# Modulated two-layer transformer trunk with sparse attention, differential attention and gated FFNs

A Trainium2 kernel in Tile, and a series of changes to it. Each change is traced through the code, then its result is given.

Two generators, one per 128-row tile of `x`, walk the same six sublayers and the same list of weight steps; the loop over `gens` lets stream 0 run up to `LAG` weight tiles ahead of stream 1. `make_block` loads up to 256 weight rows into a `raw` tile and splits each 128-row part into a high and a low F32R half in a `whl` tile, and `mm` multiplies it with three products per half into a PSUM `acc` tile. Each `yield` follows one `mm`, so attention, norms and transposes are issued between two weight steps. Modulation vectors for the next sublayer are built in the background by the items in `bg`, using `raw`, `aacc` and `tmp` tiles. Tile orders all reads and writes, and a tile whose tag has no free slot waits at its first write until an earlier tile of its tag has been released.

## The inputs

The reference program's inputs, by name, type and shape:

~~~text
x: float32 [1, 256, 1024]
c: float32 [1, 1024]
positions: int32 [1, 256]
ada_w: float32 [2, 1024, 9216]
ada_b: float32 [2, 9216]
pre_norm: float32 [2, 3, 1024]
post_norm: float32 [2, 3, 1024]
ffn_w_gate: float32 [2, 2, 1024, 2752]
ffn_w_up: float32 [2, 2, 1024, 2752]
ffn_w_down: float32 [2, 2, 2752, 1024]
dsa_w_in: float32 [1, 1024, 1736]
dsa_w_out: float32 [1, 1024, 1024]
diff_w_in: float32 [1, 1024, 3072]
diff_w_out: float32 [1, 1024, 1024]
diff_lambda: float32 [1, 4, 64]
diff_subln: float32 [1, 128]
~~~

## The kernel

This version passes the check below.

~~~python
import math
from contextlib import ExitStack
import concourse.bass as bass
import concourse.tile as tile
from concourse import mybir
from concourse._compat import with_exitstack
F32 = mybir.dt.float32
F32R = mybir.dt.float32r
I32 = mybir.dt.int32
AF = mybir.ActivationFunctionType
OP = mybir.AluOpType
AX = mybir.AxisListType
PSUM = bass.MemoryType.PSUM
D = 1024
DFF = 2752
EPS = 1e-6
INV_FREQ = [500000.0 ** (-i / 16.0) for i in range(0, 16, 2)]
NEG = -1e30
LAM_INIT = 0.8 - 0.6 * math.exp(-0.3 * 1)
FFN_CHUNKS = [(0, 1024), (1024, 1024), (2048, 704)]
LAG = 6
WBUFS = 8
AHEAD = 2
RAWBUFS = 3
def bcast_rows(ap, n):
    return bass.AP(tensor=ap.tensor, offset=ap.offset, ap=[[0, 128], [1, n]])
@with_exitstack
def trunk(ctx, tc, x, c, positions, ada_w, ada_b, pre_norm, post_norm, ffn_w_gate, ffn_w_up,
          ffn_w_down, dsa_w_in, dsa_w_out, diff_w_in, diff_w_out, diff_lambda, diff_subln, out):
    nc = tc.nc
    consts = ctx.enter_context(tc.tile_pool(name="consts", bufs=1))
    wpool = ctx.enter_context(tc.tile_pool(name="wpool", bufs=WBUFS))
    rawp = ctx.enter_context(tc.tile_pool(name="rawp", bufs=RAWBUFS))
    actp = ctx.enter_context(tc.tile_pool(name="actp", bufs=1))
    tmpp = ctx.enter_context(tc.tile_pool(name="tmpp", bufs=4))
    small = ctx.enter_context(tc.tile_pool(name="small", bufs=2))
    psum = ctx.enter_context(tc.tile_pool(name="psum", bufs=1, space=PSUM))
    def tmp(name, shape=(128, 1024), dt=F32):
        return tmpp.tile(list(shape), dt, name=name, tag="tmp")
    def acc_tile(name):
        return psum.tile([128, 2, 512], F32, name=name, tag="acc", bufs=3)
    def tr_tile(name):
        return psum.tile([128, 4, 128], F32, name=name, tag="tr", bufs=2)
    def flat(t):
        return t.rearrange("p a b -> p (a b)")
    crow = consts.tile([128, 8], F32, name="crow")
    nc.sync.dma_start(crow, c.rearrange("o (p j) -> (o p) j", j=8))
    X = []
    for t in range(2):
        xt = consts.tile([128, D], F32, name=f"x{t}")
        X.append(xt)
    nc.sync.dma_start(X[0], x[0, 0:128, :])
    nc.sync.dma_start(X[1], x[0, 128:256, :])
    jp = consts.tile([128, 128], I32, name="jp")
    nc.gpsimd.iota(jp, pattern=[[1, 128]], base=0, channel_multiplier=-1)
    ident = consts.tile([128, 128], F32, name="ident")
    nc.vector.tensor_scalar(ident, jp, 0.0, None, op0=OP.is_equal)
    cmask = consts.tile([128, 256], F32, name="cmask")
    nc.vector.memset(cmask[:, 0:128], 0.0)
    nc.vector.tensor_scalar(cmask[:, 128:256], jp, 0.0, NEG, op0=OP.is_gt, op1=OP.mult)
    ones = consts.tile([128, 128], F32, name="ones")
    nc.vector.memset(ones, 1.0)
    onesr = consts.tile([128, 128], F32R, name="onesr")
    nc.vector.tensor_copy(onesr, ones)
    dj = consts.tile([128, 128], F32, name="dj")
    mhalf = consts.tile([128, 8], F32, name="mhalf")
    nc.vector.memset(mhalf, -0.5)
    scond = consts.tile([128, 8], F32, name="scond")
    nc.scalar.activation(scond, crow, AF.Silu)
    cos2 = consts.tile([128, 2, 16], F32, name="cos2")
    sin2 = consts.tile([128, 2, 16], F32, name="sin2")
    lamneg = consts.tile([128, 1], F32, name="lamneg")
    sublnc = consts.tile([128, 1], F32, name="sublnc")
    pnT = consts.tile([128, 48], F32, name="pnT")
    def setup_norms():
        pr = small.tile([48, 128], F32, name="pnrows", bufs=1)
        nc.sync.dma_start(pr, pre_norm.rearrange("l s (k p) -> (l s k) p", p=128))
        ps = tr_tile("ps_pn")
        nc.tensor.transpose(ps[:, 0, 0:48], pr, ident[0:48, 0:48])
        nc.vector.tensor_copy(pnT, ps[:, 0, 0:48])
    def setup_rope():
        pi = small.tile([128, 2], I32, name="pi", bufs=1)
        nc.sync.dma_start(pi, positions.rearrange("o (t p) -> p (o t)", p=128))
        pf = small.tile([128, 2], F32, name="pf", bufs=1)
        nc.vector.tensor_copy(pf, pi)
        invf = small.tile([128, 8], F32, name="invf", bufs=1)
        for i in range(8):
            nc.vector.memset(invf[:, i:i + 1], INV_FREQ[i])
        ang = small.tile([128, 2, 8], F32, name="ang", bufs=1)
        for t in range(2):
            nc.vector.tensor_scalar(ang[:, t, :], invf, pf[:, t:t + 1], None, op0=OP.mult)
        kk = small.tile([128, 2, 8], F32, name="kk", bufs=1)
        magic = 12582912.0
        nc.vector.tensor_scalar(kk, ang, 1.0 / (2 * math.pi), magic, op0=OP.mult, op1=OP.add)
        nc.vector.tensor_scalar(kk, kk, magic, None, op0=OP.subtract)
        c1 = 6.28125
        c2 = math.floor((2 * math.pi - c1) * 2 ** 19) / 2 ** 19
        c3 = 2 * math.pi - c1 - c2
        for cc in (c1, c2, c3):
            nc.vector.scalar_tensor_tensor(ang, kk, -cc, ang, op0=OP.mult, op1=OP.add)
        nc.vector.tensor_scalar(ang, ang, math.pi, -math.pi, op0=OP.min, op1=OP.max)
        an = small.tile([128, 2, 8], F32, name="an", bufs=1)
        nc.vector.tensor_scalar(an, ang, -1.0, None, op0=OP.mult)
        nc.vector.tensor_tensor(an, an, ang, op=OP.max)
        nc.vector.tensor_scalar(an, an, -1.0, math.pi / 2, op0=OP.mult, op1=OP.add)
        nc.scalar.activation(sin2[:, :, 8:16], ang, AF.Sin)
        nc.scalar.activation(cos2[:, :, 0:8], an, AF.Sin)
        nc.vector.tensor_copy(cos2[:, :, 8:16], cos2[:, :, 0:8])
        nc.vector.tensor_scalar(sin2[:, :, 0:8], sin2[:, :, 8:16], -1.0, None, op0=OP.mult)
    def setup_diff():
        lb = small.tile([128, 4, 64], F32, name="lb", bufs=1)
        nc.sync.dma_start(lb.rearrange("p a b -> p (a b)"), bcast_rows(diff_lambda, 256))
        pr = small.tile([128, 2, 64], F32, name="lpr", bufs=1)
        nc.vector.tensor_tensor(pr, lb[:, 0:4:2, :], lb[:, 1:4:2, :], op=OP.mult)
        sm = small.tile([128, 2], F32, name="lsm", bufs=1)
        nc.vector.tensor_reduce(sm, pr, AX.X, OP.add)
        nc.scalar.activation(sm, sm, AF.Exp)
        nc.vector.tensor_tensor(lamneg, sm[:, 1:2], sm[:, 0:1], op=OP.subtract)
        nc.vector.tensor_scalar(lamneg, lamneg, -LAM_INIT, None, op0=OP.add)
        nc.sync.dma_start(sublnc, diff_subln.rearrange("o d -> d o"))
        nc.vector.tensor_scalar(sublnc, sublnc, 1.0 - LAM_INIT, None, op0=OP.mult)
    steps = []
    def add_matrix(w, k_tot, c0, n):
        b = 0
        while b * 256 < k_tot:
            rows = min(256, k_tot - b * 256)
            steps.append((w, b * 256, rows, c0, n))
            b += 1
    def add_ffn(l, s):
        for c0, n in FFN_CHUNKS:
            add_matrix(ffn_w_gate[l, s], D, c0, n)
            add_matrix(ffn_w_up[l, s], D, c0, n)
        add_matrix(ffn_w_down[l, s], DFF, 0, D)
    add_ffn(0, 0)
    add_matrix(dsa_w_in[0], D, 1024, 712)
    add_matrix(dsa_w_in[0], D, 0, 1024)
    add_matrix(dsa_w_out[0], D, 0, 1024)
    add_ffn(0, 1)
    add_ffn(1, 0)
    add_matrix(diff_w_in[0], D, 1024, 1024)
    add_matrix(diff_w_in[0], D, 2048, 1024)
    add_matrix(diff_w_in[0], D, 0, 1024)
    add_matrix(diff_w_out[0], D, 0, 1024)
    add_ffn(1, 1)
    W = {}
    state = {"block": 0, "made": 0}
    def make_block():
        w, k0, rows, c0, n = steps[state["block"]]
        state["block"] += 1
        raw = rawp.tile([128, 2, 1024], F32, name="raw", tag="raw")
        full = rows // 128
        nc.sync.dma_start(raw[:, 0:full, 0:n],
                          w[k0:k0 + full * 128, c0:c0 + n].rearrange("(j p) n -> p j n", p=128))
        rest = rows - full * 128
        if rest:
            nc.sync.dma_start(raw[0:rest, full, 0:n], w[k0 + full * 128:k0 + rows, c0:c0 + n])
        for j in range(full + (1 if rest else 0)):
            r = 128 if j < full else rest
            hl = wpool.tile([128, 2, 1024], F32R, name="whl", tag="whl")
            nc.scalar.copy(hl[0:r, 0, 0:n], raw[0:r, j, 0:n])
            nc.vector.tensor_tensor(hl[0:r, 1, 0:n], raw[0:r, j, 0:n],
                                    hl[0:r, 0, 0:n].bitcast(F32), op=OP.subtract)
            W[state["made"]] = hl
            state["made"] += 1
    def weight(i):
        while state["made"] <= i and state["block"] < len(steps):
            make_block()
        return W[i]
    pos = [0, 0]
    def mm(t, acc, a_hl, k, halves, first, last, rows=128):
        w = weight(pos[t])
        pos[t] += 1
        hi = a_hl[0:rows, 0, k, :]
        lo = a_hl[0:rows, 1, k, :]
        seq = []
        for lhs, part in ((hi, 0), (hi, 1), (lo, 0)):
            c0 = 0
            for hf, n in enumerate(halves):
                seq.append((hf, lhs, w[0:rows, part, c0:c0 + n], n))
                c0 += n
        seen = set()
        for i, (hf, lhs, rhs, n) in enumerate(seq):
            nc.tensor.matmul(acc[:, hf, 0:n], lhs, rhs, start=(first and hf not in seen),
                             stop=(last and i >= len(seq) - len(halves)))
            seen.add(hf)
    MOD = {}
    def ada_load(l, c0, i):
        raw = rawp.tile([128, 2, 1024], F32, name="araw", tag="raw")
        nc.sync.dma_start(raw, ada_w[l, :, c0:c0 + 1024].rearrange("(p j) n -> p j n", j=8)[:, 2 * i:2 * i + 2, :])
        return raw
    def ada_items(n, parts=(1, 0, 2)):
        l, s = divmod(n, 3)
        store = MOD.setdefault(n, {})
        items = []
        for part in parts:
            c0 = (3 * s + part) * D
            box = {}
            def begin(part=part, c0=c0, box=box):
                a = actp.tile([128, 1024], F32, name="aacc", tag="aacc", bufs=1)
                nc.gpsimd.memset(a, 0.0)
                nc.sync.dma_start(a[0:1, :], ada_b[l:l + 1, c0:c0 + 1024])
                box["a"] = a
                if part == 2:
                    pb = tmp("pnb")
                    nc.sync.dma_start(pb, bcast_rows(post_norm[l, s], D))
                    box["pb"] = pb
            def go(i, c0=c0, box=box):
                raw = ada_load(l, c0, i)
                a = box["a"]
                for j in range(2):
                    nc.vector.scalar_tensor_tensor(a, raw[:, j, :], scond[:, 2 * i + j:2 * i + j + 1], a,
                                                   op0=OP.mult, op1=OP.add)
            def end(part=part, box=box):
                a = box["a"]
                hl = rawp.tile([128, 2, 1024], F32R, name="ahl", tag="raw")
                nc.scalar.copy(hl[:, 0, :], a)
                nc.vector.tensor_tensor(hl[:, 1, :], a, hl[:, 0, :].bitcast(F32), op=OP.subtract)
                if part == 2:
                    store["pg"] = consts.tile([128, D], F32, name="pg", tag="pg", bufs=2)
                elif part == 1:
                    store["g"] = consts.tile([128, 8], F32, name="gcol", tag="gcol", bufs=2)
                else:
                    store["sh"] = consts.tile([128, 8], F32, name="shcol", tag="shcol", bufs=2)
                for hf in range(2):
                    sl = slice(hf * 512, (hf + 1) * 512)
                    ps = tr_tile("ps_m")
                    nc.tensor.matmul(flat(ps), onesr, hl[:, 0, sl], start=True, stop=False)
                    nc.tensor.matmul(flat(ps), onesr, hl[:, 1, sl], start=False, stop=True)
                    if part == 2:
                        nc.vector.scalar_tensor_tensor(store["pg"][:, sl], flat(ps), 1.0 if s == 1 else 0.5,
                                                       box["pb"][:, sl], op0=OP.mult, op1=OP.mult)
                        continue
                    col = store["g" if part else "sh"]
                    for j in range(4):
                        nc.vector.tensor_tensor_reduce(dj, ps[:, j, :], ident, 1.0, 0.0, OP.mult, OP.add,
                                                       col[:, 4 * hf + j:4 * hf + j + 1])
                if part == 1:
                    g = store["g"]
                    nc.vector.scalar_tensor_tensor(g, g, 1.0, pnT[:, 8 * n:8 * n + 8], op0=OP.add, op1=OP.mult)
            for i in range(4):
                def item(i=i, begin=begin, go=go, end=end):
                    if i == 0:
                        begin()
                    go(i)
                    if i == 3:
                        end()
                items.append(item)
        return items
    def first_part(q):
        if q == 0:
            MOD[0].update({"g": consts.tile([128, 8], F32, name="gcol", tag="gcol", bufs=2),
                      "sh": consts.tile([128, 8], F32, name="shcol", tag="shcol", bufs=2)})
            MOD[0]["rows"] = actp.tile([1, 2048], F32, name="abrow", tag="big", bufs=6)
            nc.sync.dma_start(MOD[0]["rows"], ada_b[0:1, 0:2048])
        m = MOD[0]
        ps = tr_tile("ps_mod0")
        for part in (1, 0):
            raw = rawp.tile([128, 8, 256], F32, name="fraw", tag="raw")
            c0 = part * 1024 + q * 256
            nc.sync.dma_start(raw, ada_w[0, :, c0:c0 + 256].rearrange("(p j) n -> p j n", j=8))
            a = tmp("facc", (128, 256))
            nc.vector.tensor_scalar(a, raw[:, 0, :], scond[:, 0:1], None, op0=OP.mult)
            for j in range(1, 8):
                nc.vector.scalar_tensor_tensor(a, raw[:, j, :], scond[:, j:j + 1], a, op0=OP.mult, op1=OP.add)
            for k in range(2):
                o = ps[:, 0, 2 * part + k:2 * part + k + 1]
                nc.tensor.matmul(o, m["rows"][:, c0 + k * 128:c0 + (k + 1) * 128], ones[0:1, 0:1],
                                 start=(part == 1 and k == 0), stop=False, skip_group_check=True)
                nc.tensor.matmul(o, a[:, k * 128:(k + 1) * 128], ones[:, 0:1], start=False, stop=True,
                                 skip_group_check=True)
        k = slice(2 * q, 2 * q + 2)
        nc.vector.scalar_tensor_tensor(m["g"][:, k], ps[:, 0, 2:4], 1.0, pnT[:, k], op0=OP.add, op1=OP.mult)
        nc.vector.tensor_copy(m["sh"][:, k], ps[:, 0, 0:2])
    def rstd_of(ss, n, name):
        r = small.tile([128, 8], F32, name=name, tag="rstd", bufs=4)
        nc.vector.tensor_scalar(r[:, 0:n], ss, EPS, None, op0=OP.add)
        nc.gpsimd.tensor_tensor(r[:, 0:n], r[:, 0:n], mhalf[:, 0:n], op=OP.pow)
        return r
    def split(dst, part, src, rows=128):
        nc.scalar.copy(dst[0:rows, 0, part, :], src)
        nc.vector.tensor_tensor(dst[0:rows, 1, part, :], src, dst[0:rows, 0, part, :].bitcast(F32),
                                op=OP.subtract)
    def normed(t):
        xt = X[t]
        junk = tmp("junk")
        ss = small.tile([128, 1], F32, name="ss", tag="ss", bufs=4)
        nc.scalar.activation(junk, xt, AF.Square, scale=1.0 / 32, accum_out=ss)
        r = rstd_of(ss, 1, "rpre")
        xn = tmp("xn")
        nc.vector.tensor_scalar(xn, xt, r[:, 0:1], None, op0=OP.mult)
        hT = actp.tile([128, 2, 8, 128], F32R, name=f"hT{t}", tag=f"hT{t}", bufs=1)
        return xn, hT
    def modulated(n, xn, hT, k0, m):
        g, sh = MOD[n]["g"], MOD[n]["sh"]
        h = tmp("h", (128, m, 128))
        ps = tr_tile("ps_x")
        for j in range(m):
            k = k0 + j
            nc.tensor.transpose(ps[:, j, :], xn[:, k * 128:(k + 1) * 128], ident)
        for j in range(m):
            k = k0 + j
            nc.vector.tensor_scalar(h[:, j, :], ps[:, j, :], g[:, k:k + 1], sh[:, k:k + 1],
                                    op0=OP.mult, op1=OP.add)
        split(hT, slice(k0, k0 + m), h)
    FIRST = {}
    def first_h(t, k):
        if t not in FIRST:
            for u in range(2):
                FIRST[u] = normed(u)
        if k % 2 == 0 and (k // 2) not in FIRST.setdefault("done", set()):
            FIRST["done"].add(k // 2)
            first_part(k // 2)
            for u in range(2):
                modulated(0, *FIRST[u], k, 2)
        return FIRST[t][1]
    def prenorm(t, n):
        xn, hT = normed(t)
        for q in range(2):
            modulated(n, xn, hT, 4 * q, 4)
        return hT
    def transposed(t, src, scale=None):
        hT = actp.tile([128, 2, 8, 128], F32R, name=f"aT{t}", tag=f"hT{t}", bufs=1)
        for q in range(2):
            ps = tr_tile("ps_a")
            for j in range(4):
                k = 4 * q + j
                nc.tensor.transpose(ps[:, j, :], src[:, k * 128:(k + 1) * 128], ident)
            if scale is None:
                split(hT, slice(4 * q, 4 * q + 4), ps)
            else:
                h = tmp("hs", (128, 4, 128))
                nc.vector.tensor_scalar(h, ps, scale, None, op0=OP.mult)
                split(hT, slice(4 * q, 4 * q + 4), h)
        return hT
    def postnorm(t, y, n, last=False):
        junk = tmp("junk")
        ss = small.tile([128, 1], F32, name="ss", tag="ss", bufs=4)
        nc.scalar.activation(junk, flat(y), AF.Square, scale=1.0 / 32, accum_out=ss)
        r = rstd_of(ss, 1, "rpost")
        yn = tmp("yn")
        nc.vector.scalar_tensor_tensor(yn, flat(y), r[:, 0:1], MOD[n]["pg"], op0=OP.mult, op1=OP.mult)
        nc.vector.tensor_tensor(X[t], X[t], yn, op=OP.add)
        if last:
            nc.sync.dma_start(out[0, t * 128:(t + 1) * 128, :], X[t])
    def matmuls(t, acc, a_hl, halves, k_tiles=8):
        for k in range(k_tiles):
            mm(t, acc, a_hl, k, halves, k == 0, k == k_tiles - 1)
            yield
    def ffn(t, n):
        hT = prenorm(t, n) if n else None
        acts = []
        for c0, w in FFN_CHUNKS:
            halves = (w // 2, w // 2)
            hw = w // 2
            ga = acc_tile("gate")
            if hT is None:
                for k in range(8):
                    hT = first_h(t, k)
                    mm(t, ga, hT, k, halves, k == 0, k == 7)
                    yield
            else:
                yield from matmuls(t, ga, hT, halves)
            sg = tmp("sg", (128, 2, hw))
            nc.scalar.activation(sg, ga[:, :, 0:hw], AF.Silu)
            up = acc_tile("up")
            yield from matmuls(t, up, hT, halves)
            act = tmp("act", (128, 2, hw))
            nc.vector.tensor_tensor(act, up[:, :, 0:hw], sg, op=OP.mult)
            af = flat(act)
            aT = actp.tile([128, 2, 8, 128], F32R, name="ffa", tag="big", bufs=6)
            nb = (w + 127) // 128
            for q in range(0, nb, 4):
                ps = tr_tile("ps_act")
                m = min(4, nb - q)
                fullb = m
                for j in range(m):
                    k = q + j
                    cw = min(128, w - k * 128)
                    nc.tensor.transpose(ps[0:cw, j, :], af[:, k * 128:k * 128 + cw], ident)
                    if cw < 128:
                        fullb -= 1
                split(aT, slice(q, q + fullb), ps[:, 0:fullb, :])
                if fullb < m:
                    r = w % 128
                    split(aT, slice(q + fullb, q + m), ps[0:r, fullb:m, :], rows=r)
            acts.append((aT, nb, w))
        y = acc_tile("ydown")
        kk, total = 0, sum(a[1] for a in acts)
        for aT, nb, w in acts:
            for k in range(nb):
                mm(t, y, aT, k, (512, 512), kk == 0, kk == total - 1, rows=min(128, w - k * 128))
                kk += 1
                yield
        postnorm(t, y, n, last=(n == 5))
    def rope(v, g, t):
        a = small.tile([128, 16, 16], F32, name="ra", bufs=1)
        b = small.tile([128, 16, 16], F32, name="rb", bufs=1)
        cs = cos2[:, t, None, :].to_broadcast([128, g, 16])
        s0 = sin2[:, t, None, 0:8].to_broadcast([128, g, 8])
        s1 = sin2[:, t, None, 8:16].to_broadcast([128, g, 8])
        nc.vector.tensor_tensor(a[:, 0:g, :], v[:, :, 0:16], cs, op=OP.mult)
        nc.vector.tensor_tensor(b[:, 0:g, 0:8], v[:, :, 8:16], s0, op=OP.mult)
        nc.vector.tensor_tensor(b[:, 0:g, 8:16], v[:, :, 0:8], s1, op=OP.mult)
        nc.vector.tensor_tensor(v[:, :, 0:16], a[:, 0:g, :], b[:, 0:g, :], op=OP.add)
    SH = {}
    def blocks_T(src, n, dst, engine):
        for q in range(0, n, 4):
            m = min(4, n - q)
            ps = tr_tile("ps_b")
            for j in range(m):
                nc.tensor.transpose(ps[:, j, :], src[:, (q + j) * 128:(q + j + 1) * 128], ident)
            if engine == "act":
                nc.scalar.copy(dst[:, q:q + m, :], ps[:, 0:m, :])
            else:
                nc.vector.tensor_copy(dst[:, q:q + m, :], ps[:, 0:m, :])
    def dsa(t, n):
        nk = 128 * (t + 1)
        hT = prenorm(t, n)
        if t == 0:
            SH["kk"] = small.tile([128, 2, 256], F32, name="kkT", bufs=1)
            SH["v"] = small.tile([128, 2, 64], F32, name="vdsa", bufs=1)
        kkT, v = SH["kk"], SH["v"]
        pa = acc_tile("projA")
        yield from matmuls(t, pa, hT, (384, 328))
        A = tmp("pA", (128, 712))
        nc.scalar.copy(A[:, 0:384], pa[:, 0, 0:384])
        nc.scalar.copy(A[:, 384:712], pa[:, 1, 0:328])
        rope(A[:, 128:704].rearrange("p (g d) -> p g d", d=64), 9, t)
        rope(A[:, 0:64].rearrange("p (g d) -> p g d", d=64), 1, t)
        kd = small.tile([128, 2, 2, 64], F32, name="kd", bufs=1)
        nc.vector.tensor_copy(kd[:, 0], A[:, None, 0:64].to_broadcast([128, 2, 64]))
        nc.vector.tensor_copy(kd[:, 1], A[:, None, 640:704].to_broadcast([128, 2, 64]))
        wi = small.tile([128, 8], F32, name="wi")
        nc.vector.tensor_scalar(wi, A[:, 704:712], 8 ** -0.5 * 64 ** -0.5, None, op0=OP.mult)
        nc.vector.tensor_copy(v[:, t, :], A[:, 64:128])
        B = actp.tile([128, 2048], F32, name="dsaB", tag="big", bufs=6)
        qiT = B[:, 1024:1536].rearrange("p (a b) -> p a b", b=128)
        blocks_T(A[:, 128:640], 4, qiT, "act")
        blocks_T(kd.rearrange("p a b d -> p (a b d)"), 2, kkT[:, :, t * 128:(t + 1) * 128], "act")
        C = actp.tile([128, 2, 2, 512], F32, name="dsaC", tag="big", bufs=6)
        score = B[:, 1536:1536 + nk]
        work = B[:, 1792:1792 + nk]
        per = 1024 // nk
        for g in range(0, 8, per):
            S = flat(acc_tile("dsaL"))
            at = [(j % 2) * 512 + (j // 2) * nk for j in range(per)]
            for j in range(per):
                i = g + j
                p0 = 64 * (i % 2)
                nc.tensor.matmul(S[:, at[j]:at[j] + nk], qiT[p0:p0 + 64, i // 2, :],
                                 kkT[p0:p0 + 64, 1, 0:nk], start=True, stop=True)
            rl = C[:, (g // per) % 2].rearrange("p a b -> p (a b)")
            for hf in range(2):
                nc.scalar.activation(rl[:, hf * 512:(hf + 1) * 512], S[:, hf * 512:(hf + 1) * 512], AF.Relu)
            for j in range(per):
                i = g + j
                prev = cmask[:, 256 - nk:256] if i == 0 else score
                nc.vector.scalar_tensor_tensor(score, rl[:, at[j]:at[j] + nk], wi[:, i:i + 1], prev,
                                               op0=OP.mult, op1=OP.add)
        m8 = small.tile([128, 8], F32, name="m8")
        src = score
        for r in range(8):
            nc.vector.max(m8, src)
            nc.vector.match_replace(work, m8, src, -3e38)
            src = work
        bias = small.tile([128, 256], F32, name="bias")
        nc.vector.tensor_scalar(bias[:, 0:nk], work, -2e38, NEG, op0=OP.is_gt, op1=OP.mult)
        nc.vector.tensor_tensor(bias[:, 0:nk], bias[:, 0:nk], cmask[:, 256 - nk:256], op=OP.add)
        qa = acc_tile("projQ")
        yield from matmuls(t, qa, hT, (512, 512))
        Q = actp.tile([128, 2, 1024], F32, name="dsaQ", tag="big", bufs=6)
        q, o = Q[:, 0, :], Q[:, 1, :]
        for hf in range(2):
            nc.scalar.copy(q[:, hf * 512:(hf + 1) * 512], qa[:, hf, :])
            rope(q[:, hf * 512:(hf + 1) * 512].rearrange("p (g d) -> p g d", d=64), 8, t)
        qT = B[:, 0:1024].rearrange("p (a b) -> p a b", b=128)
        blocks_T(q, 8, qT, "act")
        O = acc_tile("dsaO")
        sums = small.tile([128, 16], F32, name="sums")
        mx = small.tile([128, 16], F32, name="mx")
        ng = 1024 // nk
        for g in range(0, 16, ng):
            S = acc_tile("dsaS")
            Sf = flat(S)
            at = [(j % 2) * 512 + (j // 2) * nk for j in range(ng)]
            for j in range(ng):
                h = g + j
                p0 = 64 * (h % 2)
                nc.tensor.matmul(Sf[:, at[j]:at[j] + nk], qT[p0:p0 + 64, h // 2, :],
                                 kkT[p0:p0 + 64, 0, 0:nk], start=True, stop=True)
            attend(C, t, nk, g, [Sf[:, a:a + nk] for a in at], bias[:, 0:nk], mx, sums, 0.125, O, v, 64)
        rs = small.tile([128, 16], F32, name="rs")
        nc.vector.reciprocal(rs, sums)
        for hf in range(2):
            nc.vector.tensor_tensor(o[:, hf * 512:(hf + 1) * 512].rearrange("p (h d) -> p h d", d=64),
                                    O[:, hf, :].rearrange("p (h d) -> p h d", d=64),
                                    rs[:, hf * 8:(hf + 1) * 8, None].to_broadcast([128, 8, 64]), op=OP.mult)
        oT = transposed(t, o)
        y = acc_tile("ydsa")
        yield from matmuls(t, y, oT, (512, 512))
        postnorm(t, y, n)
    turn = [0, 0]
    def ring(C, which):
        turn[which] += 1
        return C[:, turn[which] % 2, which, :]
    def soft(C, nk, S, mask, mx, sums, h0, scale):
        cnt = len(S)
        P = ring(C, 0).rearrange("p (a b) -> p a b", b=256)
        for i in range(cnt):
            nc.vector.tensor_tensor_reduce(P[:, i, 0:nk], S[i], mask,
                                           1.0, -3.4e38, OP.add, OP.max, mx[:, h0 + i:h0 + i + 1])
        nm = small.tile([128, 2], F32, name="nm", tag="nm", bufs=4)
        nc.vector.tensor_scalar(nm[:, 0:cnt], mx[:, h0:h0 + cnt], -scale, None, op0=OP.mult)
        for i in range(cnt):
            nc.scalar.activation(P[:, i, 0:nk], P[:, i, 0:nk], AF.Exp, bias=nm[:, i:i + 1], scale=scale,
                                 accum_out=sums[:, h0 + i:h0 + i + 1])
        return P
    def attend(C, t, nk, g, S, mask, mx, sums, scale, O, v, dv):
        Of = flat(O)
        nb = nk // 128
        for j in range(0, len(S), 2):
            P = soft(C, nk, S[j:j + 2], mask, mx, sums, g + j, scale)
            ps = tr_tile("ps_p")
            for i in range(2):
                for b in range(nb):
                    nc.tensor.transpose(ps[:, i * nb + b, :], P[:, i, b * 128:(b + 1) * 128], ident)
            PT = ring(C, 1).rearrange("p (a b) -> p a b", b=128)
            nc.vector.tensor_copy(PT[:, 0:2 * nb, :], ps[:, 0:2 * nb, :])
            for i in range(2):
                h = g + j + i
                for b in range(nb):
                    nc.tensor.matmul(Of[:, h * dv:(h + 1) * dv], PT[:, i * nb + b, :], v[:, b, :],
                                     start=(b == 0), stop=(b == nb - 1), skip_group_check=True)
    def diff(t, n):
        nk = 128 * (t + 1)
        hT = prenorm(t, n)
        if t == 0:
            SH["kT"] = actp.tile([128, 8, 256], F32, name="diffk", tag="big", bufs=6)
            SH["vd"] = actp.tile([128, 2, 1024], F32, name="diffv", tag="big", bufs=6)
            SH["qT"] = actp.tile([128, 2, 8, 128], F32, name="diffq", tag="big", bufs=6)
            SH["C"] = actp.tile([128, 2, 2, 512], F32, name="diffC", tag="big", bufs=6)
        C = SH["C"]
        kT, v, qT = SH["kT"], SH["vd"], SH["qT"]
        ka = acc_tile("projK")
        yield from matmuls(t, ka, hT, (512, 512))
        k = tmp("ksb")
        for hf in range(2):
            nc.scalar.copy(k[:, hf * 512:(hf + 1) * 512], ka[:, hf, :])
            rope(k[:, hf * 512:(hf + 1) * 512].rearrange("p (g d) -> p g d", d=64), 8, t)
        blocks_T(k, 8, kT[:, :, t * 128:(t + 1) * 128], "act")
        va = acc_tile("projV")
        yield from matmuls(t, va, hT, (512, 512))
        nc.scalar.copy(v[:, t, :], flat(va))
        qa = acc_tile("projQd")
        yield from matmuls(t, qa, hT, (512, 512))
        Q = actp.tile([128, 2, 1024], F32, name="diffQ", tag="big", bufs=6)
        q, o = Q[:, 0, :], Q[:, 1, :]
        for hf in range(2):
            nc.scalar.copy(q[:, hf * 512:(hf + 1) * 512], qa[:, hf, :])
            rope(q[:, hf * 512:(hf + 1) * 512].rearrange("p (g d) -> p g d", d=64), 8, t)
        blocks_T(q, 8, qT[:, t], "act")
        O = acc_tile("diffO")
        Of = flat(O)
        mx = small.tile([128, 16], F32, name="mx")
        sums = small.tile([128, 16], F32, name="sums")
        rs = small.tile([128, 16], F32, name="rs")
        ss = small.tile([128, 8], F32, name="sso")
        nb = nk // 128
        per = 512 // nk
        def at(j, cc):
            return (j % 2) * 512 + ((j // 2) * 2 + cc) * nk
        for g in range(0, 8, per):
            S = acc_tile("diffS")
            Sf = flat(S)
            for j in range(per):
                h = g + j
                p0 = 64 * (h % 2)
                for cc in range(2):
                    a = at(j, cc)
                    nc.tensor.matmul(Sf[:, a:a + nk],
                                     qT[p0:p0 + 64, t, 4 * cc + h // 2, :],
                                     kT[p0:p0 + 64, 4 * cc + h // 2, 0:nk], start=True, stop=True)
            for j in range(per):
                h = g + j
                P = soft(C, nk, [Sf[:, at(j, cc):at(j, cc) + nk] for cc in range(2)], cmask[:, 256 - nk:256], mx, sums, 2 * h, 0.125)
                nc.vector.reciprocal(rs[:, 2 * h:2 * h + 2], sums[:, 2 * h:2 * h + 2])
                nc.vector.tensor_scalar(P[:, 1, 0:nk], P[:, 1, 0:nk], rs[:, 2 * h + 1:2 * h + 2],
                                        lamneg, op0=OP.mult, op1=OP.mult)
                nc.vector.scalar_tensor_tensor(P[:, 0, 0:nk], P[:, 0, 0:nk], rs[:, 2 * h:2 * h + 1],
                                               P[:, 1, 0:nk], op0=OP.mult, op1=OP.add)
                ps = tr_tile("ps_p")
                for b in range(nb):
                    nc.tensor.transpose(ps[:, b, :], P[:, 0, b * 128:(b + 1) * 128], ident)
                PT = ring(C, 1).rearrange("p (a b) -> p a b", b=128)
                nc.scalar.copy(PT[:, 0:nb, :], ps[:, 0:nb, :])
                for b in range(nb):
                    nc.tensor.matmul(Of[:, h * 128:(h + 1) * 128], PT[:, b, :],
                                     v[:, b, h * 128:(h + 1) * 128], start=(b == 0), stop=(b == nb - 1),
                                     skip_group_check=True)
        jk = small.tile([128, 128], F32, name="jk", bufs=1)
        for hf in range(2):
            for h in range(4 * hf, 4 * hf + 4):
                nc.scalar.activation(jk, Of[:, h * 128:(h + 1) * 128], AF.Square, scale=128 ** -0.5,
                                     accum_out=ss[:, h:h + 1])
            r = rstd_of(ss[:, 4 * hf:4 * hf + 4], 4, "rsub")
            nc.vector.tensor_tensor(o[:, hf * 512:(hf + 1) * 512].rearrange("p (h d) -> p h d", d=128),
                                    O[:, hf, :].rearrange("p (h d) -> p h d", d=128),
                                    r[:, 0:4, None].to_broadcast([128, 4, 128]), op=OP.mult)
        oT = transposed(t, o, scale=sublnc[:, 0:1])
        y = acc_tile("ydiff")
        yield from matmuls(t, y, oT, (512, 512))
        postnorm(t, y, n)
    SUB = [ffn, dsa, ffn, ffn, diff, ffn]
    NSTEP = [70, 24, 70, 70, 32, 70]
    bg = []
    def stream(t):
        for n in range(6):
            if t == 0:
                if n < 5:
                    bg.extend(ada_items(n + 1))
                total = len(bg)
                done = 0
            i = 0
            for _ in SUB[n](t, n):
                i += 1
                if t == 0 and n == 0 and i in (20, 24):
                    later.pop(0)()
                if t == 0:
                    i0 = 17 if n == 0 else 0
                    want = min(total, max(0, -(-total * (i - i0) // max(1, NSTEP[n] - 4 - i0))))
                    while done < want:
                        bg.pop(0)()
                        done += 1
                yield
            if t == 0:
                while bg:
                    bg.pop(0)()
    setup_norms()
    later = [setup_diff, setup_rope]
    bg.extend(ada_items(0, parts=(2,)))
    gens = [stream(0), stream(1)]
    alive = [True, True]
    while alive[0] or alive[1]:
        t = 0 if alive[0] and (pos[0] < pos[1] + LAG or not alive[1]) else 1
        if t == 0 or alive[1]:
            try:
                next(gens[t])
            except StopIteration:
                alive[t] = False
_INS = ['x', 'c', 'positions', 'ada_w', 'ada_b', 'pre_norm', 'post_norm', 'ffn_w_gate', 'ffn_w_up',
        'ffn_w_down', 'dsa_w_in', 'dsa_w_out', 'diff_w_in', 'diff_w_out', 'diff_lambda', 'diff_subln']
def kernel(**inputs):
    import numpy as _np
    import concourse.bacc as _bacc
    from concourse.bass_utils import run_bass_kernel_spmd as _run
    nc = _bacc.Bacc("TRN2", target_bir_lowering=False, num_devices=1)
    arrays, args = {}, []
    for name in _INS:
        a = _np.ascontiguousarray(inputs[name])
        arrays[f"in_{name}_dram"] = a
        args.append(nc.dram_tensor(f"in_{name}_dram", a.shape, mybir.dt.from_np(a.dtype), kind="ExternalInput").ap())
    args.append(nc.dram_tensor("out_0_dram", (1, 256, 1024), F32, kind="ExternalOutput").ap())
    with tile.TileContext(nc) as tc:
        trunk(tc, *args)
    r = _run(nc, [arrays], core_ids=[0])
    return r.results[0]["out_0_dram"]
~~~

## The check

Each version is built for the chip and then run in the instruction-level simulator with its race detector on. The run must end, and the outputs must be finite and agree with the reference within bounds. A version can fail by a data race (a PSUM bank conflict among them), a semaphore race, a deadlock, NaN or inf, wrong values, a read of memory that it has not written, or a refusal by the build. The simulator fills memory that was never written with NaN and refuses most reads of bytes that still belong to an earlier tile. Tile gives a tile its slot at its first write; tiles of one tag take their slots in the order in which the code first writes them, while other ready work may be reordered; a deadlock over slots is found when the kernel is built.

## Change 1, to the kernel above

~~~diff
--- before.py
+++ after.py
@@ -280,14 +280,23 @@
         nc.scalar.copy(dst[0:rows, 0, part, :], src)
         nc.vector.tensor_tensor(dst[0:rows, 1, part, :], src, dst[0:rows, 0, part, :].bitcast(F32),
                                 op=OP.subtract)
+    def sum_sq(src):
+        ss = small.tile([128, 2], F32, name="ss", tag="ss", bufs=4)
+        for hf in range(2):
+            junk = tmp("junk", (128, 512))
+            nc.scalar.activation(junk, src(hf), AF.Square, scale=1.0 / 32, accum_out=ss[:, hf:hf + 1])
+        r = small.tile([128, 1], F32, name="rstd", tag="rstd1", bufs=4)
+        nc.vector.scalar_tensor_tensor(r, ss[:, 0:1], EPS, ss[:, 1:2], op0=OP.add, op1=OP.add)
+        nc.gpsimd.tensor_tensor(r, r, mhalf[:, 0:1], op=OP.pow)
+        return r
+    def half(hf):
+        return slice(hf * 512, (hf + 1) * 512)
     def normed(t):
         xt = X[t]
-        junk = tmp("junk")
-        ss = small.tile([128, 1], F32, name="ss", tag="ss", bufs=4)
-        nc.scalar.activation(junk, xt, AF.Square, scale=1.0 / 32, accum_out=ss)
-        r = rstd_of(ss, 1, "rpre")
+        r = sum_sq(lambda hf: xt[:, half(hf)])
         xn = tmp("xn")
-        nc.vector.tensor_scalar(xn, xt, r[:, 0:1], None, op0=OP.mult)
+        for hf in range(2):
+            nc.vector.tensor_scalar(xn[:, half(hf)], xt[:, half(hf)], r, None, op0=OP.mult)
         hT = actp.tile([128, 2, 8, 128], F32R, name=f"hT{t}", tag=f"hT{t}", bufs=1)
         return xn, hT
     def modulated(n, xn, hT, k0, m):
~~~

The change adds `sum_sq`, which `normed` now uses to sum squares over two 512-column halves into two columns of `ss`, and it scales `xn` half by half. Two things are to be checked: whether the four `tmp` slots serve the two `junk` tiles and `xn` of each call in first-write order, and whether `r` equals the full-row mean square plus `EPS`, raised to -0.5.

In `normed` the `tmp` first writes come in the order `junk` for `hf = 0`, `junk` for `hf = 1`, `xn`. The activation that writes a `junk` is its only access, so its slot is free when that activation ends; both can pass through one slot, which `xn` then takes. The tightest case for `normed` is `first_h`, where `xn` of both streams stays live in two slots. The other two serve the `junk` tiles, then `facc` and `h`, whose matmuls and `split` stand before the next tile that needs the slot. Every wait points to earlier code.

`scale=1.0 / 32` under `AF.Square` gives x²/1024, and `accum_out` sums 512 of these into column `hf` of `ss`. `scalar_tensor_tensor` forms (`ss[:, 0:1]` + `EPS`) + `ss[:, 1:2]`, the mean square of all 1024 columns plus `EPS`, and GpSimd raises it to the -0.5 in `mhalf`. The two `half(hf)` slices then fill `xn` before the transposes read its eight blocks. `r` has its own tag `rstd1` with four slots.

Verdict: it passes the check.

Result: the version passed the check.

## Change 2, to the kernel above

~~~diff
--- before.py
+++ after.py
@@ -18,10 +18,10 @@
 NEG = -1e30
 LAM_INIT = 0.8 - 0.6 * math.exp(-0.3 * 1)
 FFN_CHUNKS = [(0, 1024), (1024, 1024), (2048, 704)]
-LAG = 6
-WBUFS = 8
+LAG = 5
+WBUFS = 7
 AHEAD = 2
-RAWBUFS = 3
+RAWBUFS = 4
 def bcast_rows(ap, n):
     return bass.AP(tensor=ap.tensor, offset=ap.offset, ap=[[0, 128], [1, n]])
 @with_exitstack
~~~

The change lowers `LAG` from 6 to 5 and `WBUFS` from 8 to 7, and raises `RAWBUFS` from 3 to 4. Two things are to be checked: whether seven `whl` slots hold every weight tile between `pos[1]` and the last block made for `pos[0]`, and whether the three `acc` slots still suffice for both streams under the new interleaving.

`make_block` turns 256 rows into two `whl` tiles; the last `ffn_w_down` block, 128 + 64 rows, also gives two, so blocks begin at even indices. Stream 0 steps while `pos[0] < pos[1] + LAG`, so its highest request is `pos[1] + 4`, and the block made for it reaches `pos[1] + 5`. Stream 1 still reads from `pos[1]` on: 6 live tiles in 7 slots. Every `whl` wait points at matmuls earlier in the code. The 8 KiB taken from `wpool` go to the fourth `raw`, so the two pools stay at 88 KiB.

At each `yield` a stream holds one accumulator: `gate` is read into `sg` before `up` is written, projections are copied to SBUF before the scores, and `O` is read into `o` before `y`. Between yields, attention holds two, the current `dsaS` or `diffS` and its `O`, and `soft` reads each score tile before the next is written. Two plus the other stream's one make 3, whatever `LAG` is, so each `acc` wait also points to earlier code.

Verdict: it passes the check.

Result: the version passed the check.

## Change 3, to the kernel above

~~~diff
--- before.py
+++ after.py
@@ -184,6 +184,11 @@
                              stop=(last and i >= len(seq) - len(halves)))
             seen.add(hf)
     MOD = {}
+    def ada_mod(n):
+        l, s = divmod(n, 3)
+        g = consts.tile([128, 8], F32, name="gcol", tag="gcol", bufs=2)
+        sh = consts.tile([128, 8], F32, name="shcol", tag="shcol", bufs=2)
+        return l, s, g, sh
     def ada_load(l, c0, i):
         raw = rawp.tile([128, 2, 1024], F32, name="araw", tag="raw")
         nc.sync.dma_start(raw, ada_w[l, :, c0:c0 + 1024].rearrange("(p j) n -> p j n", j=8)[:, 2 * i:2 * i + 2, :])
@@ -196,7 +201,7 @@
             c0 = (3 * s + part) * D
             box = {}
             def begin(part=part, c0=c0, box=box):
-                a = actp.tile([128, 1024], F32, name="aacc", tag="aacc", bufs=1)
+                a = actp.tile([128, 1024], F32, name="aacc", tag="aacc", bufs=2)
                 nc.gpsimd.memset(a, 0.0)
                 nc.sync.dma_start(a[0:1, :], ada_b[l:l + 1, c0:c0 + 1024])
                 box["a"] = a
~~~

The change defines a function `ada_mod` that nothing calls, and gives the `aacc` tag two buffers instead of one. Two things are to be checked: whether the second 4 KiB per partition of `aacc` fits in SBUF beside all other pools, and whether the `memset`, bias DMA, accumulation and `end` of each part all act on that part's own `aacc` tile.

Per partition, `wpool` takes 64 KiB, `rawp` 24, `tmpp` 16, and `actp` 16 for the two `hT` tags, 48 for `big` and now 8 for `aacc`: 176 KiB, or 180,224 bytes. With each tile rounded up to 32 bytes, `consts` takes 20,704 bytes and `small` 11,520. The sum is 212,448. The Trainium skill's page "SBUF — State Buffer" leaves 224 − 16, about 208 KiB (about 212,800 bytes), so the second buffer fits with a few hundred bytes to spare. `ada_mod` is only defined, so its `consts.tile` calls take nothing.

`ada_items` makes a new `box` for each part and binds it as a default argument of `begin`, `go` and `end`. `begin` stores its tile in `box["a"]`; the four `go` calls and `end` fetch that same tile. Tile orders the `memset`, the DMA into row 0, the eight accumulations and the reads in `end`, since all touch those bytes. The next part's `memset` can take the other slot early; the part after that waits for readers that stand earlier in the code.

Verdict: it passes the check.

Result: the version passed the check.

## Change 4, on top of change 1

~~~diff
--- before.py
+++ after.py
@@ -18,10 +18,12 @@
 NEG = -1e30
 LAM_INIT = 0.8 - 0.6 * math.exp(-0.3 * 1)
 FFN_CHUNKS = [(0, 1024), (1024, 1024), (2048, 704)]
-LAG = 6
+LAG = 5
 WBUFS = 8
 AHEAD = 2
 RAWBUFS = 3
+URGENT = 0
+LAZY = 0
 def bcast_rows(ap, n):
     return bass.AP(tensor=ap.tensor, offset=ap.offset, ap=[[0, 128], [1, n]])
 @with_exitstack
@@ -35,12 +37,14 @@
     tmpp = ctx.enter_context(tc.tile_pool(name="tmpp", bufs=4))
     small = ctx.enter_context(tc.tile_pool(name="small", bufs=2))
     psum = ctx.enter_context(tc.tile_pool(name="psum", bufs=1, space=PSUM))
+    def urgent():
+        return tc.high_priority(offset=URGENT)
     def tmp(name, shape=(128, 1024), dt=F32):
         return tmpp.tile(list(shape), dt, name=name, tag="tmp")
     def acc_tile(name):
-        return psum.tile([128, 2, 512], F32, name=name, tag="acc", bufs=3)
+        return psum.tile([128, 2, 512], F32, name=name, tag="acc", bufs=2)
     def tr_tile(name):
-        return psum.tile([128, 4, 128], F32, name=name, tag="tr", bufs=2)
+        return psum.tile([128, 4, 128], F32, name=name, tag="tr", bufs=4)
     def flat(t):
         return t.rearrange("p a b -> p (a b)")
     crow = consts.tile([128, 8], F32, name="crow")
@@ -342,21 +346,21 @@
                 split(hT, slice(4 * q, 4 * q + 4), h)
         return hT
     def postnorm(t, y, n, last=False):
-        junk = tmp("junk")
-        ss = small.tile([128, 1], F32, name="ss", tag="ss", bufs=4)
-        nc.scalar.activation(junk, flat(y), AF.Square, scale=1.0 / 32, accum_out=ss)
-        r = rstd_of(ss, 1, "rpost")
+        r = sum_sq(lambda hf: y[:, hf, :])
         yn = tmp("yn")
-        nc.vector.scalar_tensor_tensor(yn, flat(y), r[:, 0:1], MOD[n]["pg"], op0=OP.mult, op1=OP.mult)
-        nc.vector.tensor_tensor(X[t], X[t], yn, op=OP.add)
-        if last:
-            nc.sync.dma_start(out[0, t * 128:(t + 1) * 128, :], X[t])
+        for hf in range(2):
+            h = half(hf)
+            nc.vector.scalar_tensor_tensor(yn[:, h], y[:, hf, :], r, MOD[n]["pg"][:, h], op0=OP.mult, op1=OP.mult)
+            nc.vector.tensor_tensor(X[t][:, h], X[t][:, h], yn[:, h], op=OP.add)
+            if last:
+                nc.sync.dma_start(out[0, t * 128:(t + 1) * 128, h], X[t][:, h])
     def matmuls(t, acc, a_hl, halves, k_tiles=8):
         for k in range(k_tiles):
             mm(t, acc, a_hl, k, halves, k == 0, k == k_tiles - 1)
             yield
     def ffn(t, n):
-        hT = prenorm(t, n) if n else None
+        with urgent():
+            hT = prenorm(t, n) if n else None
         acts = []
         for c0, w in FFN_CHUNKS:
             halves = (w // 2, w // 2)
@@ -400,7 +404,8 @@
                 mm(t, y, aT, k, (512, 512), kk == 0, kk == total - 1, rows=min(128, w - k * 128))
                 kk += 1
                 yield
-        postnorm(t, y, n, last=(n == 5))
+        with urgent():
+            postnorm(t, y, n, last=(n == 5))
     def rope(v, g, t):
         a = small.tile([128, 16, 16], F32, name="ra", bufs=1)
         b = small.tile([128, 16, 16], F32, name="rb", bufs=1)
@@ -424,7 +429,8 @@
                 nc.vector.tensor_copy(dst[:, q:q + m, :], ps[:, 0:m, :])
     def dsa(t, n):
         nk = 128 * (t + 1)
-        hT = prenorm(t, n)
+        with urgent():
+            hT = prenorm(t, n)
         if t == 0:
             SH["kk"] = small.tile([128, 2, 256], F32, name="kkT", bufs=1)
             SH["v"] = small.tile([128, 2, 64], F32, name="vdsa", bufs=1)
@@ -507,7 +513,8 @@
         oT = transposed(t, o)
         y = acc_tile("ydsa")
         yield from matmuls(t, y, oT, (512, 512))
-        postnorm(t, y, n)
+        with urgent():
+            postnorm(t, y, n)
     turn = [0, 0]
     def ring(C, which):
         turn[which] += 1
@@ -542,7 +549,8 @@
                                      start=(b == 0), stop=(b == nb - 1), skip_group_check=True)
     def diff(t, n):
         nk = 128 * (t + 1)
-        hT = prenorm(t, n)
+        with urgent():
+            hT = prenorm(t, n)
         if t == 0:
             SH["kT"] = actp.tile([128, 8, 256], F32, name="diffk", tag="big", bufs=6)
             SH["vd"] = actp.tile([128, 2, 1024], F32, name="diffv", tag="big", bufs=6)
@@ -618,7 +626,8 @@
         oT = transposed(t, o, scale=sublnc[:, 0:1])
         y = acc_tile("ydiff")
         yield from matmuls(t, y, oT, (512, 512))
-        postnorm(t, y, n)
+        with urgent():
+            postnorm(t, y, n)
     SUB = [ffn, dsa, ffn, ffn, diff, ffn]
     NSTEP = [70, 24, 70, 70, 32, 70]
     bg = []
@@ -638,7 +647,8 @@
                     i0 = 17 if n == 0 else 0
                     want = min(total, max(0, -(-total * (i - i0) // max(1, NSTEP[n] - 4 - i0))))
                     while done < want:
-                        bg.pop(0)()
+                        with tc.high_priority(offset=-LAZY):
+                            bg.pop(0)()
                         done += 1
                 yield
             if t == 0:
~~~

The change sets `LAG` to 5, gives `acc` two buffers and `tr` four, splits `postnorm` into halves, and wraps several calls in `tc.high_priority` with offset zero. Two things are to be checked: whether two `acc` slots suffice while one stream needs `dsaS` and `dsaO` and the other has an open accumulator, and whether `postnorm` normalizes, updates and stores both halves of `X[t]` correctly.

With `LAG = 5`, stream 0's open `y` has 5 of its 8 steps issued when stream 1 enters attention. In `dsa`, `dsaO` takes the second `acc` slot and the next `dsaS` needs that of `ydsa`. `transposed(t, o)` splits straight from `ps` (`if scale is None`), so `postnorm` can write `junk` and free `ydsa`. In `postnorm`, `r` combines both columns of `ss`, and `h` covers both halves of `yn`, `X[t]` and `out`. Both places hold.

In `diff`, `transposed(t, o, scale=sublnc[:, 0:1])` writes `hs`, in tag `tmp`. Stream 1's first `diffS` is read for heads 0 and 1 and its slot passes to `diffO`; the second `diffS` needs the slot of stream 0's `ydiff`. That stays held at least until `sum_sq` reads it, and `junk` there follows stream 1's `hs` in first-write order. The first `hs` needs heads 0 to 3, and heads 2 and 3 need the second `diffS`. The circle is closed; stream 1's unread `diff_w_out` tiles fill all eight `whl` slots, so later weights stop too.

Verdict: it deadlocks.

Result: the version deadlocked.

~~~text
DeadlockException: Deadlock detected!
Tile whl_6991 (needed by I-6992, InstTensorCopy from kernel.py::164) is waiting for a slot of tag 'whl' (without tag= or offset=, a tile's tag is its name) of pool 'wpool' (bufs=8); all of that tag's slots are held by whl_6588, whl_6591, whl_6636, whl_6639, whl_6668, whl_6671, whl_6909, whl_6912.
Tile raw_7135 (needed by I-7136, InstDMACopy from kernel.py::156) is waiting for a slot of tag 'raw' (without tag= or offset=, a tile's tag is its name) of pool 'rawp' (bufs=3); all of that tag's slots are held by raw_6989, raw_7021, raw_7053.
Tile diffS_6747 (needed by I-6748, InstMatmult from kernel.py::597) is waiting for a slot of tag 'acc' of pool 'psum' (bufs=2); all of that tag's slots are held by diffO_6707, ydiff_6585.
[cut]
~~~

## Change 5, to the kernel above

~~~diff
--- before.py
+++ after.py
@@ -22,6 +22,8 @@
 WBUFS = 8
 AHEAD = 2
 RAWBUFS = 3
+URGENT = 0
+LAZY = 0
 def bcast_rows(ap, n):
     return bass.AP(tensor=ap.tensor, offset=ap.offset, ap=[[0, 128], [1, n]])
 @with_exitstack
@@ -35,12 +37,14 @@
     tmpp = ctx.enter_context(tc.tile_pool(name="tmpp", bufs=4))
     small = ctx.enter_context(tc.tile_pool(name="small", bufs=2))
     psum = ctx.enter_context(tc.tile_pool(name="psum", bufs=1, space=PSUM))
+    def urgent():
+        return tc.high_priority(offset=URGENT)
     def tmp(name, shape=(128, 1024), dt=F32):
         return tmpp.tile(list(shape), dt, name=name, tag="tmp")
     def acc_tile(name):
-        return psum.tile([128, 2, 512], F32, name=name, tag="acc", bufs=3)
+        return psum.tile([128, 2, 512], F32, name=name, tag="acc", bufs=2)
     def tr_tile(name):
-        return psum.tile([128, 4, 128], F32, name=name, tag="tr", bufs=2)
+        return psum.tile([128, 4, 128], F32, name=name, tag="tr", bufs=4)
     def flat(t):
         return t.rearrange("p a b -> p (a b)")
     crow = consts.tile([128, 8], F32, name="crow")
@@ -391,7 +395,8 @@
                 mm(t, y, aT, k, (512, 512), kk == 0, kk == total - 1, rows=min(128, w - k * 128))
                 kk += 1
                 yield
-        postnorm(t, y, n, last=(n == 5))
+        with urgent():
+            postnorm(t, y, n, last=(n == 5))
     def rope(v, g, t):
         a = small.tile([128, 16, 16], F32, name="ra", bufs=1)
         b = small.tile([128, 16, 16], F32, name="rb", bufs=1)
@@ -533,7 +538,8 @@
                                      start=(b == 0), stop=(b == nb - 1), skip_group_check=True)
     def diff(t, n):
         nk = 128 * (t + 1)
-        hT = prenorm(t, n)
+        with urgent():
+            hT = prenorm(t, n)
         if t == 0:
             SH["kT"] = actp.tile([128, 8, 256], F32, name="diffk", tag="big", bufs=6)
             SH["vd"] = actp.tile([128, 2, 1024], F32, name="diffv", tag="big", bufs=6)
@@ -609,7 +615,8 @@
         oT = transposed(t, o, scale=sublnc[:, 0:1])
         y = acc_tile("ydiff")
         yield from matmuls(t, y, oT, (512, 512))
-        postnorm(t, y, n)
+        with urgent():
+            postnorm(t, y, n)
     SUB = [ffn, dsa, ffn, ffn, diff, ffn]
     NSTEP = [70, 24, 70, 70, 32, 70]
     bg = []
@@ -629,7 +636,8 @@
                     i0 = 17 if n == 0 else 0
                     want = min(total, max(0, -(-total * (i - i0) // max(1, NSTEP[n] - 4 - i0))))
                     while done < want:
-                        bg.pop(0)()
+                        with tc.high_priority(offset=-LAZY):
+                            bg.pop(0)()
                         done += 1
                 yield
             if t == 0:
~~~

The change gives `acc` two buffers and `tr` four, keeps `LAG` at 6, and wraps some calls in `tc.high_priority` with offset zero. Two things are to be checked: whether an accumulator the other stream holds open can finish and free its `acc` slot while `dsaO` or `diffO` is held, and whether every `dsaS` or `diffS` can be read out before the slot it occupies is needed.

Stream 1 issues its `diff` attention when `pos[0]` is `pos[1] + 6`, so stream 0 has issued 6 of the 8 steps of `ydiff`. The eight `diff_w_out` tiles fit the eight `whl` slots, so the last two steps can complete. The slot, however, is held until `postnorm` reads `y`, and that activation first writes `junk` in tag `tmp`. Stream 1's step stands earlier in the code and holds `h = tmp("hs", (128, 4, 128))`. So `junk` waits for `hs`, `hs` for `o`, and `o` for `diffO`.

With `nk` of 256, `per` is 2 and each `diffS` serves two heads. The first is read out by `soft` into `ring(C, 0)`, and its slot passes to `diffO`. The second, for heads 2 and 3, finds both slots taken by `diffO` and `ydiff`. The first `hs` needs heads 0 to 3, hence this `diffS`: the circle is closed. Behind it, stream 1's `ydiff` never reads the eight `whl` tiles, and three `raw` blocks of the next FFN wait for them.

Verdict: it deadlocks.

Result: the version deadlocked.

~~~text
DeadlockException: Deadlock detected!
Tile whl_6916 (needed by I-6917, InstTensorCopy from kernel.py::164) is waiting for a slot of tag 'whl' (without tag= or offset=, a tile's tag is its name) of pool 'wpool' (bufs=8); all of that tag's slots are held by whl_6520, whl_6523, whl_6568, whl_6571, whl_6600, whl_6603, whl_6841, whl_6844.
Tile raw_7053 (needed by I-7054, InstDMACopy from kernel.py::156) is waiting for a slot of tag 'raw' (without tag= or offset=, a tile's tag is its name) of pool 'rawp' (bufs=3); all of that tag's slots are held by raw_6914, raw_6946, raw_6978.
Tile diffS_6691 (needed by I-6692, InstMatmult from kernel.py::586) is waiting for a slot of tag 'acc' of pool 'psum' (bufs=2); all of that tag's slots are held by diffO_6651, ydiff_6517.
[cut]
~~~

## Change 6, on top of change 1

~~~diff
--- before.py
+++ after.py
@@ -18,10 +18,12 @@
 NEG = -1e30
 LAM_INIT = 0.8 - 0.6 * math.exp(-0.3 * 1)
 FFN_CHUNKS = [(0, 1024), (1024, 1024), (2048, 704)]
-LAG = 6
+LAG = 5
 WBUFS = 8
 AHEAD = 2
 RAWBUFS = 3
+URGENT = 0
+LAZY = 0
 def bcast_rows(ap, n):
     return bass.AP(tensor=ap.tensor, offset=ap.offset, ap=[[0, 128], [1, n]])
 @with_exitstack
@@ -35,12 +37,14 @@
     tmpp = ctx.enter_context(tc.tile_pool(name="tmpp", bufs=4))
     small = ctx.enter_context(tc.tile_pool(name="small", bufs=2))
     psum = ctx.enter_context(tc.tile_pool(name="psum", bufs=1, space=PSUM))
+    def urgent():
+        return tc.high_priority(offset=URGENT)
     def tmp(name, shape=(128, 1024), dt=F32):
         return tmpp.tile(list(shape), dt, name=name, tag="tmp")
     def acc_tile(name):
-        return psum.tile([128, 2, 512], F32, name=name, tag="acc", bufs=3)
+        return psum.tile([128, 2, 512], F32, name=name, tag="acc", bufs=2)
     def tr_tile(name):
-        return psum.tile([128, 4, 128], F32, name=name, tag="tr", bufs=2)
+        return psum.tile([128, 4, 128], F32, name=name, tag="tr", bufs=4)
     def flat(t):
         return t.rearrange("p a b -> p (a b)")
     crow = consts.tile([128, 8], F32, name="crow")
@@ -400,7 +404,8 @@
                 mm(t, y, aT, k, (512, 512), kk == 0, kk == total - 1, rows=min(128, w - k * 128))
                 kk += 1
                 yield
-        postnorm(t, y, n, last=(n == 5))
+        with urgent():
+            postnorm(t, y, n, last=(n == 5))
     def rope(v, g, t):
         a = small.tile([128, 16, 16], F32, name="ra", bufs=1)
         b = small.tile([128, 16, 16], F32, name="rb", bufs=1)
@@ -424,7 +429,8 @@
                 nc.vector.tensor_copy(dst[:, q:q + m, :], ps[:, 0:m, :])
     def dsa(t, n):
         nk = 128 * (t + 1)
-        hT = prenorm(t, n)
+        with urgent():
+            hT = prenorm(t, n)
         if t == 0:
             SH["kk"] = small.tile([128, 2, 256], F32, name="kkT", bufs=1)
             SH["v"] = small.tile([128, 2, 64], F32, name="vdsa", bufs=1)
@@ -507,7 +513,8 @@
         oT = transposed(t, o)
         y = acc_tile("ydsa")
         yield from matmuls(t, y, oT, (512, 512))
-        postnorm(t, y, n)
+        with urgent():
+            postnorm(t, y, n)
     turn = [0, 0]
     def ring(C, which):
         turn[which] += 1
@@ -542,7 +549,8 @@
                                      start=(b == 0), stop=(b == nb - 1), skip_group_check=True)
     def diff(t, n):
         nk = 128 * (t + 1)
-        hT = prenorm(t, n)
+        with urgent():
+            hT = prenorm(t, n)
         if t == 0:
             SH["kT"] = actp.tile([128, 8, 256], F32, name="diffk", tag="big", bufs=6)
             SH["vd"] = actp.tile([128, 2, 1024], F32, name="diffv", tag="big", bufs=6)
~~~

The change sets `LAG` to 5, gives `acc` two buffers and `tr` four, and wraps several `prenorm` and `postnorm` calls in `tc.high_priority` with offset zero. Two things are to be checked: whether the `acc` tiles of both streams can always obtain two slots in first-write order during attention, and whether the matmuls that complete an open accumulator can get their `whl` and `raw` tiles meanwhile.

With `LAG = 5`, stream 1 issues its `diff` attention when stream 0 has issued 5 of the 8 steps of `ydiff`, which holds one `acc` slot. The first `diffS` takes the other; with `nk` of 256 it serves two heads, `soft` reads both, and the slot passes to `diffO`, held until `o` is written. The second `diffS`, for heads 2 and 3, finds both slots taken.

The three steps that `ydiff` lacks read the last three of eight `diff_w_out` tiles, and eight `whl` slots hold all eight, so these matmuls complete. But `ydiff` stays held at least until `postnorm` reads it in the activation that first writes `junk`, tag `tmp`. Stream 1's step stands earlier and contains `h = tmp("hs", (128, 4, 128))`, so `junk` must follow `hs`.

The first `hs` needs heads 0 to 3 of `diffO`, and heads 2 and 3 need the second `diffS`, which waits for `ydiff`. The circle is closed. The eight `whl` tiles stay unread by stream 1, and the next FFN's blocks fill the three `raw` slots.

Verdict: it deadlocks.

Result: the version deadlocked.

~~~text
DeadlockException: Deadlock detected!
Tile whl_6955 (needed by I-6956, InstTensorCopy from kernel.py::164) is waiting for a slot of tag 'whl' (without tag= or offset=, a tile's tag is its name) of pool 'wpool' (bufs=8); all of that tag's slots are held by whl_6556, whl_6559, whl_6604, whl_6607, whl_6636, whl_6639, whl_6877, whl_6880.
Tile raw_7095 (needed by I-7096, InstDMACopy from kernel.py::156) is waiting for a slot of tag 'raw' (without tag= or offset=, a tile's tag is its name) of pool 'rawp' (bufs=3); all of that tag's slots are held by raw_6953, raw_6985, raw_7017.
Tile diffS_6715 (needed by I-6716, InstMatmult from kernel.py::597) is waiting for a slot of tag 'acc' of pool 'psum' (bufs=2); all of that tag's slots are held by diffO_6675, ydiff_6553.
[cut]
~~~
